# A change to a kernel

A Trainium2 kernel in Tile. Each change is traced through the code before it is run; then its result is given, and at the end why.

## The inputs

From the reference program:

~~~python
D_MODEL = 1024
BATCH = 1
SEQ = 512
DEPTH = 2
BRANCH_WIDTH = 512
N_BRANCHES = 3
SWA_Q_HEADS = 8
SWA_KV_HEADS = 2
SWA_GROUP = SWA_Q_HEADS // SWA_KV_HEADS
SWA_HEAD_DIM = BRANCH_WIDTH // SWA_Q_HEADS
WINDOW = 128
N_BUCKETS = 32
MAX_DISTANCE = 128
CONV_CHANNELS = BRANCH_WIDTH
CONV_WIDTH = 31
MLA_HEADS = 8
MLA_Q_RANK = 256
MLA_KV_RANK = 128
MLA_NOPE_DIM = 64
MLA_ROPE_DIM = 32
MLA_V_DIM = BRANCH_WIDTH // MLA_HEADS
ROPE_THETA = 10000.0
Q_BLOCK = 128
D_FF = 4 * D_MODEL
EPS = 1e-6
NEG_INF = -1e30
IN_SPLIT_SIZES = (
    SWA_Q_HEADS * SWA_HEAD_DIM,
    SWA_KV_HEADS * SWA_HEAD_DIM,
    SWA_KV_HEADS * SWA_HEAD_DIM,
    2 * CONV_CHANNELS,
    MLA_Q_RANK,
    MLA_KV_RANK,
    MLA_ROPE_DIM,
    N_BRANCHES * D_MODEL,
)
IN_COLS = sum(IN_SPLIT_SIZES)
IN_SPLIT_POINTS = tuple(sum(IN_SPLIT_SIZES[: i + 1]) for i in range(len(IN_SPLIT_SIZES) - 1))
GRID_W = 64
CTX_LEN = 256
F32 = jnp.float32
A_HEADS = 4
A_QK_DIM = 64
A_V_DIM = 2 * A_QK_DIM
def setup_inputs(seed=0):
    out = dict(first_inputs(seed))
    for name, value in second_inputs(seed + 1).items():
        if name != "x":
            out[name + "_2"] = value
    return out
def setup_inputs(seed=0):
    import zlib
    import numpy as np
    out = dict(_drawn_inputs(seed))
    spreads = {}
    factors = {'swa_sinks': 8.0,
     'g_q_norm': 8.0,
     'g_kv_norm': 5.289,
     'b_dw': 2.92,
     'b_conv_ln': 5.789,
     'l0_norm1_2': 4.492,
     'l0_lam_q1_2': 5.845,
     'l0_lam_k1_2': 3.059,
     'l0_lam_q2_2': 8.0,
     'l0_lam_k2_2': 8.0,
     'l0_subln_2': 5.529,
     'l0_w2_f_2': 8.0,
     'l0_w2_b_2': 8.0,
     'l0_a0_2': 8.0,
     'l0_lnx_w_2': 8.0,
     'l0_lnx_b_2': 30.43,
     'l1_norm1_2': 2.926,
     'l1_norm2_2': 3.063,
     'l1_conv_b_2': 28.349,
     'l1_a_log_f_2': 3.648,
     'l1_d_skip_2': 64.0,
     'l1_ssm_norm_2': 25.604,
     'l1_gk_b_f_2': 8.0,
     'l1_gk_b_b_2': 8.0,
     'l1_gla_norm_2': 8.0,
     'l0_norm2_2': 4.138}
    for name, (base, spread) in spreads.items():
        noise = np.random.default_rng([zlib.crc32(name.encode()), seed]).standard_normal(out[name].shape)
        drawn = base * np.exp(spread * noise) if base else spread * noise
        out[name] = __import__('jax').numpy.asarray(drawn.astype(out[name].dtype))
    for name, factor in factors.items():
        out[name] = (out[name] * factor).astype(out[name].dtype)
    return out
~~~

## The kernel

This version passes the check below. Parts that the changes do not touch are left out, as marked.

~~~python
import math
from contextlib import ExitStack
import numpy as np
import concourse.bass as bass
import concourse.tile as tile
from concourse import mybir
F32 = mybir.dt.float32
F32R = mybir.dt.float32r
I32 = mybir.dt.int32
U16 = mybir.dt.uint16
BF16 = mybir.dt.bfloat16
AF = mybir.ActivationFunctionType
# ... lines 13 to 16 left out
P = 128
T = 512
TC = 256
NEG = -1.0e30
EPS = 1e-6
class Build:
# ... lines 23 to 60 left out
    def ch(self, name, dt=F32, n=T, tag="c", p=P):
        return self.tl([p, n], dt, tag, name)
    def tl(self, shape, dt=F32, tag="c", name=None):
# ... lines 64 to 67 left out
    def phase(self, side=None, **bufs):
        kw = {"side": side} if side else {}
        g = self.tc.tile_pool(name=self.nm("phase"), bufs=1, reuse_waits="tile", **kw)
        b = self
        class Ph:
            def __enter__(s):
                s.entry = (g.__enter__(), bufs)
                b.phases.append(s.entry)
                return s
            def __exit__(s, *a):
                b.phases.remove(s.entry)
                return g.__exit__(*a)
            def close(s):
                s.__exit__(None, None, None)
        return Ph()
# ... lines 83 to 121 left out
        g = self.tc.tile_pool(name=self.nm("ps"), bufs=1, space=PSUM, reuse_waits="tile")
# ... lines 123 to 150 left out
    def split(self, src, n=T, scale=None, tag="h", p=P, lo_tag=None):
        nc = self.nc
        hi = self.ch("hi", F32R, n, tag, p=p)
        lo = self.ch("lo", F32R, n, lo_tag or tag, p=p)
# ... lines 155 to 162 left out
    def load_w(self, src, kc, cols=P):
# ... lines 164 to 167 left out
        raw, hi, lo = t("raw", F32, 2), t("whi", F32R, self.wparts), t("wlo", F32R, self.wparts)
# ... lines 169 to 174 left out
        nc.scalar.copy(out=hi, in_=raw)
# ... lines 176 to 179 left out
        t.matmul(ps, w[0], x[0], start=start, stop=False)
        t.matmul(ps, w[0], x[1], start=False, stop=False)
        t.matmul(ps, w[1], x[0], start=False, stop=stop)
    def gemm(self, src, xs, n=T, m=P, w=None, tag="g"):
        kc = len(xs)
        hi, lo = w or self.load_w(src.rearrange("p (k m) -> p k m", k=kc), kc, m)
        ps = self.psum(tag)
# ... lines 187 to 192 left out
        ps = [self.psum("g") for _ in ws]
# ... lines 194 to 201 left out
    def gemm_level(self, ps, ws, xs, n=T, k0=0, kc=None):
        kc = kc or len(xs)
        for k in range(k0, len(xs)):
# ... lines 205 to 208 left out
    def sumsq(self, chunks, n=T, scale=None):
# ... lines 210 to 213 left out
        for i, c in enumerate(chunks[1:]):
# ... lines 215 to 231 left out
    def sums(self, accs, n=T, pst="m"):
        nb = n // P
        ps = self.psum(pst)
        for i, acc in enumerate(accs):
# ... lines 236 to 261 left out
    def bcast(self, r, nb, tag="R", pst="m", to=None):
        nc = self.nc
        ps = self.psum(pst)
        for b in range(nb):
            nc.tensor.matmul(ps[:, b * P:(b + 1) * P], r[:, b:b + 1].to_broadcast([P, P]), self.ident,
                             start=True, stop=True)
        R = to if to is not None else self.ch("R", n=nb * P, tag=tag)
        nc.scalar.copy(out=R, in_=ps[:, :nb * P])
        return R
    def prep_rope(self):
# ... lines 272 to 274 left out
        nc.sync.dma_start(out=pi, in_=A["positions"].to_broadcast([P, T]))
# ... lines 276 to 283 left out
        nc.vector.tensor_scalar(out=k, in0=k, scalar1=MAGIC, scalar2=None, op0=ALU.subtract)
        kh = t("kh")
        nc.vector.tensor_scalar(out=kh, in0=k, scalar1=MAGIC * 2048, scalar2=MAGIC * 2048,
                                op0=ALU.add, op1=ALU.subtract)
        kl = t("kl")
        nc.vector.tensor_tensor(out=kl, in0=k, in1=kh, op=ALU.subtract)
# ... lines 290 to 308 left out
    def prep_bias(self):
# ... lines 310 to 318 left out
        nc.gpsimd.tensor_tensor(out=d, in0=pq.unsqueeze(2).to_broadcast([P, 4, P]), in1=pk, op=ALU.subtract)
# ... lines 320 to 327 left out
        for b in range(4):
            nc.sync.dma_start(out=bd[b].rearrange("h q k -> q h k"),
                              in_=neg.unsqueeze(1).to_broadcast([P, 8, 256]))
# ... lines 331 to 342 left out
        for k in range(3):
            rb.append(self.sm("rb", 32, "rb", bufs=3, dt=BF16))
            nc.vector.tensor_copy(out=rb[k], in_=rest)
            if k < 2:
                r = self.sm("rr", 32, "rr", bufs=2)
                nc.vector.tensor_tensor(out=r, in0=rest, in1=rb[k], op=ALU.subtract)
# ... lines 349 to 352 left out
        for i in range(8):
            pb = self.psum("sc")
            for j in range(4):
                ps = self.psum("m")
                for g in range(4):
                    q = 32 * j + 8 * g + i
                    nc.tensor.matmul(ps[32 * g:32 * g + 32], idr[:, q:q + 1].to_broadcast([P, 32]), bkr,
# ... lines 360 to 368 left out
                for k, w in enumerate(rb):
# ... lines 370 to 383 left out
    def mul_out(self, ps, R, tag="c", n=T, p=P):
# ... lines 385 to 387 left out
    def layer_first(self, l, x, accs, hs, follow, extra):
        nc, A = self.nc, self.A
        W = lambda name, i: A[name][l, i]
        with self.phase(**MIX1):
# ... lines 392 to 397 left out
        with self.phase(u2=32, mraw=3, macc=2):
# ... lines 399 to 430 left out
        cq, _ = self.gemm_group([W("w_in", 8 + c) for c in range(2)], hs, ws=self.ws if l == 0 else None)
        R, _ = self.rstd(hacc, 1024, EPS)
        cq = [self.mul_out(ps, R) for ps in cq]
        ckv = self.mul_out(self.gemm(W("w_in", 10), hs), R)
        ps = self.gemm(A["w_kpe"][l], hs, m=32)
# ... lines 436 to 466 left out
        for _ in branch(1, yb):
            pass
        return ms
    def mlp(self, hs, acc, up, down, x, after, n=T):
        nc = self.nc
        for qd in range(4):
# ... lines 473 to 482 left out
                us.append(self.split(u, n=n, tag="u2"))
                yield
            for c in range(8):
                ps = self.gemm(down(qd * 8 + c), us, n=n)
                nc.vector.tensor_tensor(out=x[c], in0=ps[:, :n], in1=x[c], op=ALU.add)
                if qd == 3:
                    after(c)
                yield
    def tok_major(self, src, p=P, nb=4, tag="c"):
        nc = self.nc
        ps = self.psum("m")
        for b in range(nb):
            nc.tensor.transpose(ps[:, b * p:(b + 1) * p], src[:, b * P:(b + 1) * P], self.ident[:p, :p])
        o = self.ch("tok", n=nb * p, tag=tag)
        nc.scalar.copy(out=o, in_=ps[:, :nb * p])
        return o.rearrange("p (b f) -> p b f", b=nb)
# ... lines 499 to 523 left out
        ps = self.psum("m")
        nc.tensor.matmul(ps, self.ones, s, start=True, stop=True)
# ... lines 526 to 530 left out
        R, _ = self.rstd(acc, 512, EPS)
# ... lines 532 to 549 left out
    def mla(self, l, cq, ckv, kpe, out):
# ... lines 551 to 557 left out
        qs = [self.split(cq[c], scale=gq[:, c:c + 1], tag="y1") for c in range(2)]
        Rk, rk = self.rstd(self.sumsq([ckv]), 128, EPS)
        ks = [self.split(ckv, scale=gk[:, 0:1], tag="y1")]
        sw = self.shuffle16(kpe, 32)
        k1 = self.ch("k1", p=32)
        nc.vector.tensor_tensor(out=k1, in0=kpe, in1=self.cosT[:32], op=ALU.mult)
        nc.vector.tensor_tensor(out=sw, in0=sw, in1=self.sinT[:32], op=ALU.mult)
        nc.vector.tensor_tensor(out=k1, in0=k1, in1=sw, op=ALU.add)
# ... lines 566 to 568 left out
        for b in range(4):
            ps = self.psum("g")
            s = slice(b * P, (b + 1) * P)
            self.mm3(ps, (ks[0][0][:, s], ks[0][1][:, s]), (whi, wlo), True, True)
# ... lines 573 to 575 left out
        for hp in range(4):
            if hp % 2 == 0:
                ps = self.gemm(W("w_qup", 4 + hp // 2), qs)
# ... lines 579 to 587 left out
            ps = self.gemm(W("w_qup", hp), qs)
# ... lines 589 to 593 left out
            ps = self.gemm(W("w_kup", hp), ks)
            for i in range(2):
                rows = slice(64 * i, 64 * i + 64)
                nc.vector.tensor_tensor(out=kh[i][0:64], in0=ps[rows], in1=Rk[rows], op=ALU.mult)
                nc.scalar.copy(out=kh[i][64:96], in_=k1)
            yps = self.psum("y")
            for i in range(2):
                h = 2 * hp + i
                pT = [self.ch("pT", tag="pT") for _ in range(4)]
                for qb in range(4):
                    n = (qb + 1) * P
                    ps = self.psum("sc")
                    nc.tensor.matmul(ps[:, :n], qh[i][0:96, qb * P:n], kh[i][0:96, 0:n], start=True, stop=True)
                    self.softmax_causal(ps, n, rq[:, qb:qb + 1])
                    pr = self.pr
                    tp = self.psum("tr")
                    for kb in range(qb + 1):
                        nc.tensor.transpose(tp[:, kb * P:(kb + 1) * P], pr[:, kb * P:(kb + 1) * P], self.ident)
                    for kb in range(qb + 1):
                        nc.scalar.copy(out=pT[kb][:, qb * P:n], in_=tp[:, kb * P:(kb + 1) * P])
# ... lines 614 to 638 left out
    def swa(self, l, q, kk, v, out):
# ... lines 640 to 643 left out
        for b in range(4):
            nk = 1 if b == 0 else 2
            N = nk * P
            k0 = 0 if b == 0 else (b - 1) * P
            yps = self.psum("y")
            for g in range(2):
# ... lines 650 to 652 left out
                S = self.tl([P, 4, 256], F32, "S")
                for pr in range(2):
                    ps = self.psum("sc")
                    for i in range(2):
                        c = 2 * pr + i
                        nc.tensor.matmul(ps[:, i * N:(i + 1) * N], q[c][rows, b * P:(b + 1) * P],
                                         kk[rows, k0:k0 + N], start=True, stop=True)
                    nc.vector.tensor_tensor(out=S[:, 2 * pr:2 * pr + 2, :N],
                                            in0=ps[:, :2 * N].rearrange("p (i n) -> p i n", i=2),
                                            in1=bias[:, 2 * pr:2 * pr + 2, 256 - N:], op=ALU.add)
                m = self.sm("m", 4, "sw4")
                nc.vector.tensor_reduce(out=m, in_=S[:, :, :N], axis=AX.X, op=ALU.max)
# ... lines 665 to 669 left out
                nc.vector.tensor_tensor(out=es, in0=sk, in1=m, op=ALU.subtract)
                nc.scalar.activation(out=es, in_=es, func=AF.Exp)
                sums = self.sm("sums", 4, "sw4")
                for c in range(4):
                    nc.scalar.activation(out=S[:, c, :N], in_=S[:, c, :N], func=AF.Exp, bias=nm[:, c:c + 1],
# ... lines 675 to 678 left out
                for c in range(4):
                    nc.scalar.activation(out=S[:, c, :N], in_=S[:, c, :N], func=AF.Copy, scale=r[:, c:c + 1])
# ... lines 681 to 690 left out
            for c in range(4):
                nc.scalar.copy(out=yhi[c][:, sl], in_=yps[:, c * P:(c + 1) * P])
                nc.vector.tensor_tensor(out=ylo[c][:, sl], in0=yps[:, c * P:(c + 1) * P],
                                        in1=yhi[c][:, sl].bitcast(F32), op=ALU.subtract)
# ... lines 695 to 701 left out
    def condition(self):
        nc = self.nc
        cs = self.const.tile([P, 8, 2], F32, name="cs")
# ... lines 705 to 712 left out
        nc.vector.tensor_tensor(out=cs, in0=th.rearrange("p (c s) -> p c s", s=2),
                                in1=cc.rearrange("p (c s) -> p c s", s=2), op=ALU.mult)
        self.cs = cs
    def mod(self, i):
# ... lines 717 to 722 left out
        for r in range(6):
            ns = 2 if i == 0 or r < 2 else 1
            acc = [self.ch("macc", n=1024, tag="macc") for _ in range(ns)]
            for k in range(8):
                rw = self.ch("mraw", n=1024, tag="mraw")
                nc.sync.dma_start(out=rw, in_=self.A[f"mod_w{i}"][r, k])
                for s in range(ns):
                    if k == 0:
                        nc.scalar.mul(acc[s], rw, self.cs[:, k, s:s + 1])
                    else:
                        nc.vector.scalar_tensor_tensor(out=acc[s], in0=rw, scalar=self.cs[:, k, s:s + 1], in1=acc[s],
# ... lines 734 to 740 left out
            st = self.ch("mst", n=256, tag="tmp")
            nc.scalar.copy(out=st, in_=ps[:, :256])
            ps = self.psum("tr")
            for hf in range(2):
                nc.tensor.transpose(ps[:, hf * P:(hf + 1) * P], st[:, hf * P:(hf + 1) * P], self.ident)
# ... lines 746 to 774 left out
        ps = self.sums(accs)
# ... lines 776 to 783 left out
    def affine(self, x, n, gs, R, sh, tag, pool=None):
        nc = self.nc
        out = []
        for c in range(8):
            out.append((self.ch("hi", F32R, n, tag), self.xtile(n, F32R, pool) if pool else self.ch("lo", F32R, n, tag)))
        def make(cols=slice(0, n)):
            for c in range(8):
                hi, lo = (t[:, cols] for t in out[c])
# ... lines 792 to 795 left out
                nc.vector.scalar_tensor_tensor(out=lo, in0=t, scalar=sh[:, c:c + 1], in1=hi.bitcast(F32),
                                               op0=ALU.add, op1=ALU.subtract)
        return out, make
    def context(self, md):
# ... lines 800 to 802 left out
        ph = self.phase(side="right", hc=8).__enter__()
        step, accs, _ = self.follow(xc, TC)
# ... lines 805 to 816 left out
    def layer_even(self, x, accs, px, md, stages):
        nc, A = self.nc, self.A
        xd = self.dram.tile([8, P, T], F32, name="xd")
        for c in range(8):
            nc.sync.dma_start(out=xd[c], in_=x[c])
        hc, pc = self.ctx0
# ... lines 823 to 829 stand in the diff
                    first = self.diff_inputs(0, hl, hc)
                with self.banks(g=2, sc=2, tr=1, y=1):
                    oa = self.diff_attention(first, hl, hc)
                    ft = {}
                    feats = self.rwkv_features(ft, hl, hc)
                    for _ in range(EARLY):
# ... lines 836 to 838 left out
            with self.phase(**RWE):
# ... lines 840 to 843 left out
                late = self.phase(side="right", **RWL).__enter__()
                with self.phase(**RWP), self.banks(**RWB):
# ... lines 846 to 855 left out
    def out_proj(self, xd, oa, ob, tail, late, md, r1):
        nc = self.nc
        W = self.A["l0_w_out"]
        with self.phase(h=16), self.banks(g=4, z=2, mm=2):
# ... lines 860 to 874 left out
            for _ in self.gemm_level(first, ws, hl, k0=7):
                pass
            more = self.phase(hc=16, R=1, tmp=2).__enter__()
# ... lines 878 to 900 left out
        return x, xc, px, wp, [st[1] for st in steps]
    def mlp2(self, i, x, xc, accs, md, pre=None):
        nc, A = self.nc, self.A
        both = xc is not None
        with self.phase(h=16, hc=16, R=2, tmp=3, u2=16, u2c=16), self.banks(g=6, m=1):
# ... lines 906 to 920 left out
            def up(e):
# ... lines 922 to 925 left out
                for j in range(4):
# ... lines 927 to 930 left out
                    for s, (_, n) in enumerate(streams):
# ... lines 932 to 936 left out
            def down(e, us):
                st = [(us[s], streams[s][1]) for s in range(len(streams))]
                ws = []
                order = [(c, s) for c in range(8) for s in range(len(st))]
                if e == 7 and both:
                    order[8:] = [(c, s) for s in range(2) for c in range(4, 8)]
                for c, s in order:
# ... lines 944 to 947 left out
                    xs, n = st[s]
# ... lines 949 to 962 left out
            return [st[1] for st in steps]
    def diff_inputs(self, h, hl, hc):
        nc, A = self.nc, self.A
        streams = [(hl, T), (hc, TC)]
        N = TC + T
        W = [A["l0_w_in"][part * 4 + h] for part in range(3)]
        if h == 0:
            self.axial = [self.ch("ax", tag="ax") for _ in range(2)]
            for i, t in enumerate(self.axial):
# ... lines 972 to 975 left out
        qk = []
        for part in range(2):
            pl, pc = (pls[part], pcs[part]) if h == 0 else self.gemm2(W[part], streams)
            t = self.ch("qk", n=N, tag="q2")
            nc.scalar.copy(out=t[:, 0:TC], in_=pc[:, :TC])
            u = self.ch("u", tag="tmp")
            nc.scalar.copy(out=u, in_=pl)
            sw = self.shuffle16(u)
# ... lines 984 to 990 stand in the diff
        nc.scalar.copy(out=u[:, 0:TC], in_=pc[:, :TC])
        nc.vector.tensor_copy(out=u[:, TC:], in_=pl)
        for b0, nb in ((0, 2), (2, 4)):
            tp = self.psum("tr")
            for b in range(nb):
                nc.tensor.transpose(tp[:, b * P:(b + 1) * P], u[:, (b0 + b) * P:(b0 + b + 1) * P], self.ident)
            nc.scalar.copy(out=v[:, b0:b0 + nb, :], in_=tp[:, :nb * P].rearrange("p (b f) -> p b f", b=nb))
        return qk[0], qk[1], v
    def diff_attention(self, first, hl, hc):
# ... lines 1000 to 1004 left out
        ps = self.psum("m")
# ... lines 1006 to 1009 left out
        nc.vector.tensor_tensor(out=nlam, in0=ex[:, 1:2], in1=ex[:, 0:1], op=ALU.subtract)
# ... lines 1011 to 1013 left out
        N = TC + T
        outs = []
        for h in range(4):
            q, k, v = first if h == 0 else self.diff_inputs(h, hl, hc)
            o = self.ch("oa", n=N, tag="oa")
            for qb in range(6):
                nk = 2 if qb < 2 else 6
                n = nk * P
                pm = []
                for mp in range(2):
                    rows = slice(64 * mp, 64 * mp + 64)
# ... lines 1025 to 1032 stand in the diff
                    p = self.ch("p", n=N, tag="pp")
                    sm = self.sm("sum", 1)
                    nc.scalar.activation(out=p[:, :n], in_=ps[:, :n], func=AF.Exp, bias=m, scale=0.125, accum_out=sm)
                    r = self.sm("rec", 1)
                    nc.vector.reciprocal(out=r, in_=sm)
                    pm.append((p, r))
# ... lines 1039 to 1043 left out
                wT = self.ch("wT", n=N, tag="wT")
                for k0 in range(0, nk, 4):
                    k1 = min(nk, k0 + 4)
                    tp = self.psum("tr")
                    for kb in range(k0, k1):
                        nc.tensor.transpose(tp[:, (kb - k0) * P:(kb - k0 + 1) * P], p0[:, kb * P:(kb + 1) * P], self.ident)
                    nc.scalar.copy(out=wT[:, k0 * P:k1 * P], in_=tp[:, :(k1 - k0) * P])
                yp = self.psum("y")
                for kb in range(nk):
                    nc.tensor.matmul(yp[:, :P], v[:, kb, :], wT[:, kb * P:(kb + 1) * P], start=kb == 0, stop=kb == nk - 1)
                nc.vector.tensor_copy(out=o[:, qb * P:(qb + 1) * P], in_=yp[:, :P])
            for s, n in ((slice(0, TC), TC), (slice(TC, N), T)):
# ... lines 1056 to 1085 left out
    def wide(self, fn, n=768, tag="g"):
        out = []
        for lo in range(0, n, 512):
            hi = min(n, lo + 512)
            ps = self.psum(tag)
            fn(ps[:, :hi - lo], lo, hi)
            out.append((ps, lo, hi))
        return out
    def head_stat(self, sq, nb=6, mul=1.0, add=0.0, floor=None, tag="f"):
        nc = self.nc
        ps = self.psum("mm")
# ... lines 1097 to 1100 left out
        ps = ps[:, 0:64 * nb:32]
# ... lines 1102 to 1108 left out
        nc.scalar.copy(out=rb.rearrange("p (x t) -> p x t", t=64), in_=r.unsqueeze(2).to_broadcast([P, 2 * nb, 64]))
        def fn(ps, lo, hi):
            for b in range(lo // P, hi // P):
                nc.tensor.matmul(ps[:, b * P - lo:(b + 1) * P - lo], rb[:, b * P:(b + 1) * P], self.ident,
# ... lines 1113 to 1115 left out
    def rwkv_start(self, ft, feats):
        nc = self.nc
        N = 768
        self.bones = self.cvec("bones")
        self.rowm = self.cvec("rowm")
        self.scan1 = one = self.ch("scan1", BF16, n=N, tag="one")
# ... lines 1122 to 1133 left out
        for _ in feats:
# ... lines 1135 to 1148 left out
    def rwkv(self, ft, pairs, preps):
        nc = self.nc
        self.tt = [self.tl([P, 4, P], F32, "Tt", "Tt") for _ in range(RWL["Tt"])]
        self.bd = [self.tl([P, 4, 4, 16], F32, "B", "B") for _ in range(RWP["B"])]
# ... lines 1153 to 1158 left out
    def rwkv_drive(self, pairs, preps, prep, post):
# ... lines 1160 to 1167 left out
        def step(key):
            try:
                next(run[key])
            except StopIteration as e:
                del run[key]
# ... lines 1173 to 1176 left out
        def rounds():
            nonlocal nxt, started, rnd
            while len(out) < 4:
# ... lines 1180 to 1187 left out
                    started += 1
                for n in sorted(grp):
                    c, gi, d = groups[n]
                    if gi == 0 or (c, d, gi - 1) in S:
                        if c not in ys:
                            ys[c] = self.ch("y", n=768, tag="y3" if c < 3 else "feat"), set()
                        run["c", n] = self.rwkv_chain(d, order[d][gi], grp.pop(n), S.get((c, d, gi - 1)), *ys[c])
                rnd += 1
                keys = sorted(run, key=lambda k: ("cptq".index(k[0][0]), k[1]))
                cs, i = [k for k in keys if k[0] == "c"], 0
                for key in list(keys):
                    if key[0] == "t":
                        i += 1
                        if i > 1 and RWI[min(i, 4)]:
                            j = keys.index(key)
                            keys[j:j] = cs
                for key in keys:
                    if key not in run or key != ("q", 3) and rnd % RWR.get(key[0], 1):
                        continue
                    fin, val = step(key)
                    if not fin:
                        continue
                    kind, n = key
                    if kind == "prep":
                        pairs[n] = val
# ... lines 1213 to 1230 left out
    def lora(self, w, x, rows, c, fn):
        nc = self.nc
        def mm(ps, lo, hi):
            nc.tensor.matmul(ps, w[rows, c * P:(c + 1) * P], x[rows, lo:hi], start=True, stop=True)
        for ps, lo, hi in self.wide(mm, 768, "mm"):
            fn(ps[:, :hi - lo], slice(lo, hi))
    def rwkv_prep(self, c, ft):
        nc = self.nc
        r, k, v, wa, one = ft[c], ft[4 + c], ft[8 + c], ft[12], self.scan1
        N = 768
        TT = nc.vector.tensor_tensor
# ... lines 1242 to 1244 left out
        F = lambda name, tag="f": self.ch(name, n=N, tag=tag)
        hb = self.sm("hb", 6, "hb", bufs=2)
        for i, nm in enumerate(("l0_w0_f", "l0_w0_b", "l0_a0")):
# ... lines 1248 to 1269 left out
        for ps, lo, hi in (yield from self.head_stat(t, floor=1e-24)):
            TT(out=kk[:, lo:hi], in0=ps[:, :hi - lo], in1=kk[:, lo:hi], op=ALU.mult)
# ... lines 1272 to 1276 left out
        TT(out=k, in0=k, in1=t, op=ALU.mult)
        yield
        TS(out=a, in0=a, scalar1=0.5, scalar2=0.5, op0=ALU.mult, op1=ALU.add)
        TT(out=a, in0=a, in1=kk, op=ALU.mult)
        yield
        return r, k, v, kk, a, L
    def rwkv_post(self, c, pr, gd, y):
        nc = self.nc
        N = 768
        TT = nc.vector.tensor_tensor
# ... lines 1287 to 1291 left out
        t = self.ch("t", n=N, tag=tag)
        self.dump(f"ywkv_{c}", y)
        for ps, lo, hi in self.wide(lambda ps, lo, hi: nc.tensor.matmul(ps, self.bones, y[:, lo:hi], start=True, stop=True),
                                    N, "mm"):
            STT(out=y[:, lo:hi], in0=ps[:, :hi - lo], scalar=-1.0 / 64, in1=y[:, lo:hi], op0=ALU.mult, op1=ALU.add)
# ... lines 1297 to 1299 left out
        for ps, lo, hi in (yield from self.head_stat(t, mul=1.0 / 64, add=64e-5, tag=tag)):
            TT(out=y[:, lo:hi], in0=ps[:, :hi - lo], in1=y[:, lo:hi], op=ALU.mult)
# ... lines 1302 to 1305 left out
        for ps, lo, hi in self.wide(lambda ps, lo, hi: nc.tensor.matmul(ps, self.bones, t[:, lo:hi], start=True, stop=True),
                                    N, "mm"):
            TT(out=v[:, lo:hi], in0=ps[:, :hi - lo], in1=v[:, lo:hi], op=ALU.mult)
        yield
        TT(out=y, in0=y, in1=v, op=ALU.add)
        yield
        self.lora(self.cvec("l0_g2"), gd, slice(0, P), c,
                  lambda ps, s: TT(out=v[:, s], in0=ps, in1=y[:, s], op=ALU.mult))
# ... lines 1314 to 1317 left out
    def rwkv_group(self, d, g, n, r, k, v, kk, ka, L):
        nc = self.nc
        TT = nc.vector.tensor_tensor
# ... lines 1321 to 1331 left out
        nc.scalar.copy(out=ge, in_=G[:, :, 64 if d == 0 else 0])
        AR = self.ar[n % RWN[0]]
        for e in range(2):
            rows = slice(64 * e, 64 * e + 64)
            TT(out=AR[rows, :, 0, e, :], in0=V4(kk)[rows], in1=G[rows, :, prev], op=ALU.mult)
            TT(out=AR[rows, :, 1, e, :], in0=V4(r)[rows], in1=G[rows, :, now], op=ALU.mult)
        BK = self.tl([P, 4, 2, 64], F32, "bk", "BK")
        TT(out=BK[:, :, 0, :], in0=V4(ka), in1=Gi, op=ALU.mult)
        TT(out=BK[:, :, 1, :], in0=V4(k), in1=Gi, op=ALU.mult)
# ... lines 1341 to 1343 left out
        for j2 in range(2):
# ... lines 1345 to 1348 left out
            TT(out=Mh[:, 2 * j2:2 * j2 + 2].rearrange("p j a e t -> p j (a e t)"),
               in0=ps.rearrange("p (x t) -> p x t", x=2), in1=mk.unsqueeze(1).to_broadcast([P, 2, 256]), op=ALU.mult)
# ... lines 1351 to 1353 left out
        blocks = lambda t: t.rearrange("p (x c) -> p x c", x=4)
# ... lines 1355 to 1361 left out
        nc.scalar.copy(out=TV, in_=msk("i32").unsqueeze(1).to_broadcast([P, 4, 32]))
        D = self.tl([P, 4, P], F32, "D")
        nc.scalar.copy(out=D, in_=self.ident.unsqueeze(1).to_broadcast([P, 4, P]))
        N0 = self.tl([P, P], F32, "n0")
        nc.vector.transpose(out=N0, in_=NV.rearrange("p j t -> p (j t)"))
        def update(lev, data):
            w = 1 << lev
            m = msk(f"m{d}{lev}").rearrange("p (b k w) -> p b k w", b=4, w=w).bitcast(U16)
            mv = msk(f"v{d}{lev}").rearrange("p (k w) -> p k w", w=w).bitcast(U16)
# ... lines 1371 to 1373 left out
            bs = slice(0, 4) if lev < 4 else slice(d, 4, 2)
            sh = [P, 4, 4 if lev < 4 else 2, k, w]
            nc.vector.copy_predicated(out=dv[:, :, bs], mask=m[:, bs].unsqueeze(1).to_broadcast(sh),
                                      data=data.unsqueeze(2).to_broadcast(sh))
            nc.vector.copy_predicated(out=tv, mask=mv.unsqueeze(1).to_broadcast([P, 4, k, w]), data=data)
        update(0, N0.rearrange("p (j k z w) -> p j k z w", j=4, z=2, w=1)[:, :, :, d, :])
        yield
        jm = blocks(msk("jm"))
        for lev in range(1, 6):
            w = 1 << lev
            ps = self.psum("lv")
            nc.tensor.transpose(ps[:, 384:512], TV.rearrange("p j t -> p (j t)"), self.ident)
            W = NV if lev < 5 else AV[:, :, 32 * (1 - d):32 * (2 - d)]
            for j in range(4):
                nc.tensor.matmul(ps[32 * j:32 * j + 32, 0:64], W[:, j, :], half(D[:, j, :], d, w),
                                 start=True, stop=True, skip_group_check=True)
            if lev == 5:
                break
            Tt = self.tl([P, P], F32, "tt")
            nc.scalar.copy(out=Tt, in_=ps[:, 384:512])
            B = self.bd[self.nbd % len(self.bd)]
            self.nbd += 1
            if lev in RWV:
                TT(out=B, in0=blocks(ps[:, 0:64]).unsqueeze(2).to_broadcast([P, 4, 4, 16]),
                   in1=jm[:, :, 0:16].unsqueeze(1).to_broadcast([P, 4, 4, 16]), op=ALU.mult)
            else:
                for j in range(4):
                    rows = slice(32 * j, 32 * j + 32)
                    nc.scalar.copy(out=B[rows, :, j, :], in_=blocks(ps[rows, 0:64]))
            yield
            for b in range(4):
                nc.tensor.matmul(ps[32 * b:32 * b + 32, 64:128], Tt[:, 32 * b:32 * b + 32],
                                 B[:, b].rearrange("p j c -> p (j c)"), start=True, stop=True, skip_group_check=True)
            update(lev, ps[:, 64:128].rearrange("p (j k w) -> p j k w", j=4, w=w))
            yield
        Bs = self.tl([P, 64], F32, "bs")
        nc.scalar.copy(out=Bs, in_=ps[:, 0:64])
        B = self.tl([P, 2, 4, 32], F32, "B5")
        TT(out=B, in0=half(ps[:, 384:512], 1 - d, 32).unsqueeze(2).to_broadcast([P, 2, 4, 32]),
           in1=jm.unsqueeze(1).to_broadcast([P, 2, 4, 32]), op=ALU.mult)
# ... lines 1414 to 1416 left out
        for b in range(4):
            rows = slice(32 * b, 32 * b + 32)
            nc.scalar.copy(out=Tt[rows, :, rows], in_=blocks(F[rows]))
        yield
        for e in range(2):
            rows = slice(64 * e + 32 * d, 64 * e + 32 * d + 32)
            nc.tensor.matmul(ps[rows, 128:256], Bs[:, 32 * e:32 * e + 32], B[:, e].rearrange("p j c -> p (j c)"),
                             start=True, stop=True, skip_group_check=True)
            c0 = 64 * e + 32 * (1 - d)
            nc.scalar.copy(out=Tt[rows, :, c0:c0 + 32], in_=blocks(ps[rows, 128:256]))
        q3 = lambda ps: ps.rearrange("p (j t) -> p j t", j=4)
        ps = self.psum("mm")
# ... lines 1429 to 1431 left out
        nc.scalar.copy(out=KBt, in_=q3(ps))
        UV = self.tl([P, 4, 2, 64], F32, "uv", "UV")
        ps = self.psum("mm")
# ... lines 1435 to 1440 left out
    def rwkv_chain(self, d, g, grp, S, y, done):
        nc = self.nc
        TT = nc.vector.tensor_tensor
        gs, AR, Mh, Tt, KBt, UV = grp
        for j in (range(4) if d == 0 else range(3, -1, -1)):
# ... lines 1446 to 1477 left out
            if (g, j) in done:
                TT(out=yc, in0=yp, in1=yc, op=ALU.add)
# ... lines 1480 to 1482 left out
            Sn = self.tl([P, 64], F32, "st", "S")
# ... lines 1484 to 1487 left out
            S = Sn
            yield
        return S
    def layer_odd(self, x, xc, accs, px, md, stages):
# ... lines 1492 to 1496 left out
        outer = self.phase(xs=4, z=4, g=4).__enter__()
        with self.phase(B=2, xtok=2, Btok=1, k=2, PQ=4, X=1, tok=1, one=1, cv=1), self.phase(C=2, q=2):
            self.consts("cv4")
            ph = self.phase(side="right", h=8).__enter__()
            with self.phase(side="right", hc=8, tmp=4, raw=3, R=1, dtr=2), self.banks(g=4, m=1, tr=2):
# ... lines 1502 to 1505 left out
            ps = self.phase(cb=2, cv=1, sw=5, shs=2, xw=2, sst=9, tmp=2, R=1, ssq=1).__enter__()
            with self.banks(g=2, tr=1, r=2, y=2, s=1):
# ... lines 1508 to 1514 left out
                with self.phase(side="right", R=2, ssq=4, **{f"{t}{c}": n for t, n in GLA.items() for c in range(2)}):
# ... lines 1516 to 1522 left out
                    with self.phase(h=8), self.weights():
# ... lines 1524 to 1533 left out
        with self.phase(R=2, tmp=4), self.banks(m=2):
# ... lines 1535 to 1553 left out
        step, accs, _ = self.follow(x)
# ... lines 1555 to 1586 left out
    def odd_features(self, f, hl, hc):
# ... lines 1588 to 1590 left out
        N = 768
# ... lines 1592 to 1597 left out
        def conv(i):
# ... lines 1599 to 1609 left out
            o = self.ch("xbc", tag="xs" if i < 4 else "B" if both else "C")
# ... lines 1611 to 1618 left out
        def both(i, dst):
            pl, pc = self.gemm2(Wt[i], [L, C])
            nc.scalar.copy(out=dst[:, 0:TC], in_=pc[:, :TC])
            nc.scalar.copy(out=dst[:, TC:N], in_=pl)
        for i in range(8):
            conv(i)
            yield
            if i in (2, 3):
                k.append(self.ch("k", n=N, tag="k"))
                both(12 + i, k[-1])
                yield
            if i == 3:
                f["vtok"] = vtok = self.tl([P, 6, 512], F32, "xtok", "vtok")
            if i >= 4:
                t = self.ch("v", n=N, tag="raw")
                both(12 + i, t)
                self.to_tokens(t, list(range(6)), vtok, (i - 4) * P)
                yield
        f.update(xs=xbc[:4], B=xbc[4:6], C=xbc[6:], k=k)
    def odd_prep(self, f):
        nc = self.nc
        TT = nc.vector.tensor_tensor
        TS = nc.vector.tensor_scalar
        STT = nc.vector.scalar_tensor_tensor
        N = 768
        dtr, gdr = f["dtr"], f["gdr"]
        self.one128 = self.ch("one", BF16, n=N, tag="one")
# ... lines 1646 to 1650 left out
        f["X"] = X = self.tl([P, N], F32, "X", "X")
        nc.gpsimd.memset(X, 0.0)
        ls = self.tl([P, 4, N], F32, "xtok", "ls")
        f["PQ"] = PQ = [[self.ch("PQ", n=N, tag="PQ") for _ in range(2)] for _ in range(2)]
# ... lines 1655 to 1663 left out
        rows = slice(0, 40)
        l = self.ch("l", n=N, tag="raw")
        nc.scalar.activation(out=l[rows], in_=dtr[rows], func=AF.Abs)
        nc.scalar.activation(out=l[rows], in_=l[rows], func=AF.Exp, scale=-1.0)
        for i, (c, d) in enumerate(cd):
# ... lines 1669 to 1677 left out
        nc.scalar.copy(out=X[64:104], in_=dtr[rows])
        TS(out=dtr[rows], in0=dtr[rows], scalar1=na[rows], scalar2=None, op0=ALU.mult)
        for d, r0 in enumerate((0, 32)):
            self.scan128(X, dtr, slice(r0, r0 + 8), d == 1)
        yield
        for i, (c, d) in enumerate(cd):
            pq = PQ[c][d]
            STT(out=pq, in0=pq, scalar=0.0, in1=ls[:, i], op0=ALU.min, op1=ALU.subtract)
# ... lines 1686 to 1689 left out
        self.to_tokens(X, list(range(6)), tok, 0)
        es = self.sm("es", 96, "es", bufs=1)
        nc.vector.memset(es, 0.0)
        for d, r0 in enumerate((0, 32)):
            rows = slice(r0, r0 + 8)
            ends = X[rows].rearrange("p (j t) -> p j t", t=P)[:, :, 127 if d == 0 else 0]
            TT(out=es[rows, d * 48:(d + 1) * 48].rearrange("p (h j) -> p h j", j=6),
               in0=ends.unsqueeze(1).to_broadcast([8, 8, 6]),
               in1=self.ident[rows, r0:r0 + 8].unsqueeze(2).to_broadcast([8, 8, 6]), op=ALU.mult)
        ps = self.psum("m")
        nc.tensor.matmul(ps[:, :96], self.ones, es, start=True, stop=True)
        en = self.sm("en", 96, "en", bufs=1)
        nc.scalar.copy(out=en, in_=ps[:, :96])
# ... lines 1703 to 1707 left out
        for d in range(2):
# ... lines 1709 to 1712 left out
            TT(out=w3[:, :, d, :], in0=w3[:, :, d, :], in1=tok[:, :, 64 + 32 * d:72 + 32 * d], op=ALU.mult)
# ... lines 1714 to 1739 left out
    def swish(self, ps, n=T, tag="tmp"):
# ... lines 1741 to 1753 left out
    def to_tokens(self, src, blocks, dst, c0, tag="tr", b1=0):
        nc = self.nc
        for b0 in range(0, len(blocks), 4):
            bs = blocks[b0:b0 + 4]
            ps = self.psum(tag)
            for i, b in enumerate(bs):
# ... lines 1760 to 1762 left out
    def ssd(self, f):
        nc = self.nc
        TT = nc.vector.tensor_tensor
        TS = nc.vector.tensor_scalar
        STT = nc.vector.scalar_tensor_tensor
        X, tok, xtok, Btok, xs, Bf, Cf = (f[k] for k in ("X", "tok", "xtok", "Btok", "xs", "B", "C"))
# ... lines 1769 to 1771 left out
        for g in range(2):
# ... lines 1773 to 1777 left out
            for d in range(2):
                TT(out=cb[d].rearrange("p (j t) -> p j t", t=P), in0=ps.rearrange("p (j t) -> p j t", t=P),
                   in1=self.cvec("ssdF" if d == 0 else "ssdB").unsqueeze(1).to_broadcast([P, 4, P]), op=ALU.mult)
            yield
            st, S = {}, [None, None]
            for i in range(5):
                for d in range(2):
                    j = ([0, 1, 2, 3, 4] if d == 0 else [1, 0, 5, 4, 3])[i]
                    xw = self.tl([P, 4, 64], F32, "xw")
                    TT(out=xw, in0=xtok[:, j, g * 256:(g + 1) * 256].rearrange("p (h q) -> p h q", q=64),
                       in1=w3[:, j, d, 4 * g:4 * g + 4].unsqueeze(2).to_broadcast([P, 4, 64]), op=ALU.mult)
# ... lines 1789 to 1791 left out
                    Sn = self.tl([P, 4, 64], F32, "sst" if i else "shs", "st")
# ... lines 1793 to 1795 left out
                    else:
                        TT(out=Sn, in0=S[d], in1=ev[:, d, 4 * g:4 * g + 4, j].unsqueeze(2).to_broadcast([P, 4, 64]),
                           op=ALU.mult)
                        TT(out=Sn, in0=p3, in1=Sn, op=ALU.add)
                    S[d] = Sn
                    if i:
                        st[d, i - 1 if d == 0 else 4 - i] = Sn
                    yield
            for c in (2 * g, 2 * g + 1):
                yp = self.psum("y")
                for e in range(2):
                    h = 2 * c + e
                    rows = slice(64 * e, 64 * e + 64)
                    for d in range(2):
                        R = self.psum("r")
                        nc.tensor.matmul(R, self.ident[:, 32 * d + h:32 * d + h + 1].to_broadcast([P, P]), X[:, TC:],
# ... lines 1812 to 1825 left out
                        TT(out=Ct, in0=Ct, in1=Cf[g], op=ALU.mult)
                        TT(out=E, in0=E, in1=cb[d], op=ALU.mult)
                        yield
                        for j in range(4):
# ... lines 1830 to 1832 left out
                            nc.tensor.matmul(yp[rows, s], st[d, j][:, h % 4, :], Ct[:, s],
# ... lines 1834 to 1836 left out
                TT(out=y, in0=y, in1=f["z"][c], op=ALU.mult)
# ... lines 1838 to 1841 left out
            for i, t in enumerate(pair):
# ... lines 1843 to 1845 left out
    def gla(self, c, f):
        nc = self.nc
        TT = nc.vector.tensor_tensor
        STT = nc.vector.scalar_tensor_tensor
        N = 768
        PQ, vtok, q, k, g = f["PQ"][c], f["vtok"], f["q"][c], f["k"][c], f["g"]
        outs = f.setdefault("od", {})
        IT = 1.0 / 16.0
        st = {}
        for d in range(2):
# ... lines 1856 to 1858 left out
            kh = self.ch("kh", n=N, tag=f"wide{c}")
            TT(out=kh.rearrange("p (j t) -> p j t", t=P), in0=end.to_broadcast([P, 6, P]), in1=p3, op=ALU.subtract)
            nc.scalar.activation(out=kh, in_=kh, func=AF.Exp, scale=IT)
            TT(out=kh, in0=kh, in1=k, op=ALU.mult)
            yield
            kt = self.tl([P, 6, P], F32, f"ktok{c}")
            self.to_tokens(kh, list(range(6)), kt, 0)
# ... lines 1866 to 1868 left out
            S = None
            for i, j in enumerate([0, 1, 2, 3, 4] if d == 0 else [1, 0, 5, 4, 3]):
                ps = self.psum("s")
                for e in range(2):
                    rows = slice(64 * e, 64 * e + 64)
                    nc.tensor.matmul(ps[rows, :P], kt[:, j, rows], vtok[:, j, (2 * c + e) * P:(2 * c + e + 1) * P],
# ... lines 1875 to 1880 left out
                S = Sn
                if i:
                    st[d, i - 1 if d == 0 else 4 - i] = Sn
# ... lines 1884 to 1888 left out
        def products(kt, qt, mask, first):
            for e in range(2):
# ... lines 1891 to 1897 left out
                else:
                    nc.vector.copy_predicated(
                        out=att[e].rearrange("p (j t) -> p j t", t=P),
                        mask=mask.bitcast(I32).unsqueeze(1).to_broadcast([P, 4, P]),
                        data=ps.rearrange("p (j t) -> p j t", t=P))
        for li, b in enumerate((64, 32, 16, 8, 4, 2, 1)):
# ... lines 1904 to 1907 left out
            if b > 1:
                dl = [self.ch("dl", tag=f"gw{c}") for _ in range(2)]
                for t, src, mid in ((dl[0], Pf, Pm), (dl[1], Qb, Qm)):
                    TT(out=t.rearrange("p (n x) -> p n x", x=2 * b), in0=src.rearrange("p (n x) -> p n x", x=2 * b),
                       in1=mid.to_broadcast([P, nb, 2 * b]), op=ALU.subtract)
# ... lines 1913 to 1916 left out
            else:
                for hf, src, mid in ((1, Pf, Pm), (0, Qb, Qm)):
                    TT(out=V(qd)[:, :, hf], in0=V(src)[:, :, hf], in1=mid.to_broadcast([P, nb, b]), op=ALU.subtract)
                nc.scalar.activation(out=qd, in_=qd, func=AF.Exp, scale=IT)
            TT(out=qd, in0=qd, in1=q, op=ALU.mult)
            if b > 1:
                TT(out=kd, in0=kd, in1=kl, op=ALU.mult)
# ... lines 1924 to 1927 left out
        q2 = self.ch("q2", tag=f"gw{c}")
        nc.scalar.mul(q2, q, 2.0)
        yield
        products(kl, q2, self.ident, False)
        qs = []
        for d in range(2):
            t = self.ch("qs", tag=f"gw{c}")
            nc.scalar.activation(out=t, in_=(Pf, Qb)[d], func=AF.Exp, scale=IT)
            TT(out=t, in0=t, in1=q, op=ALU.mult)
            qs.append(t)
        yield
        ys = []
        for e in range(2):
# ... lines 1941 to 1943 left out
            for j in range(4):
                s = slice(j * P, (j + 1) * P)
                nc.tensor.matmul(yp[:, s], vtok[:, 2 + j, h * P:(h + 1) * P], att[e][:, s], start=True, stop=False)
                nc.tensor.matmul(yp[:, s], st[0, j][rows], qs[0][rows, s], start=False, stop=False)
                nc.tensor.matmul(yp[:, s], st[1, j][rows], qs[1][rows, s], start=False, stop=True)
# ... lines 1949 to 1952 left out
        Rs, _ = self.rstds([self.sumsq([y]) for y in ys], 128, EPS, tag="r")
        for e, (y, R) in enumerate(zip(ys, Rs)):
            h = 2 * c + e
            STT(out=y, in0=y, scalar=self.cvec("l1_gla_norm"), in1=R, op0=ALU.mult, op1=ALU.mult)
            TT(out=g[h], in0=y, in1=g[h], op=ALU.mult)
            outs[h] = g[h]
    def main(self, stages=("first", "second")):
# ... lines 1960 to 1964 left out
        with self.phase(cv=1):
# ... lines 1966 to 1973 left out
    def first(self, x, cv2, stages):
        nc, A = self.nc, self.A
        with self.small(), self.phase(**HOLD1), self.banks(g=3, m=1, sc=2, tr=1, y=1):
# ... lines 1977 to 2006 left out
MIX1 = {"c": 12, "y1": 8, "y2": 8, "u": 4, "gate": 2, "qh": 8, "pT": 4, "pr": 2,
        "bias": 1, "S": 1}
MOD_STEPS = 102, 70
CONV_RATE, SWA_STEPS, REST_STEPS = (0.3, 0.6, 1.45), 11.5, 18
IN_STEPS, BIAS_STEPS, CTX_STEPS = 13.7, 39.7, 12
# ... lines 2012 to 2017 stand in the diff
RWP = dict(y3=2, grp=3, bk=3, av=3, nv=3, tv=3, D=3, n0=1, tt=3, bs=2, B=3, B5=1)
RWL = dict(mh=5, kbt=5, uv=5, Tt=6, ge=6, ar=5)
RWC = dict(st=5, zs=6)
TAIL_STEPS = 50
RWV = ()
RWI = (0, 0, 0, 0, 0)
CV_OFF, CV_COLS, MSK = {}, {}, {}
def _pm(v):
    v = np.asarray(v)
    return np.ascontiguousarray(v.reshape(-1, P).T)
def _tiles(w, cols):
    w = np.asarray(w)
    K = w.shape[0]
    out = [w[:, c].reshape(K // P, P, len(c)).transpose(1, 0, 2).reshape(P, -1) for c in cols]
# ... lines 2032 to 2041 left out
def host_arrays(I):
# ... lines 2043 to 2154 left out
    st = (i64[:, None] < i64[None, :]).astype(np.float32)
    inc = st + np.eye(64)
# ... lines 2157 to 2163 left out
    for d, (x, y) in enumerate(((st, inc), (st.T, inc.T))):
# ... lines 2165 to 2171 left out
    mc.append(("jm", np.kron(np.eye(4), np.ones((32, 32)))))
# ... lines 2173 to 2215 left out
~~~

## The check

Each version is built for the chip and then run in the instruction-level simulator with its race detector on. The run must end, and the outputs must be finite and agree with the reference within bounds. A version can fail by a data race, a semaphore race, a deadlock, NaN or inf, wrong values, a read of memory that it has not written, or a refusal by the build. The simulator fills memory that was never written with NaN and refuses most reads of bytes that still belong to an earlier tile. Tile gives a tile its slot at its first write; tiles of one tag take their slots in the order in which the code first writes them, while other ready work may be reordered; a deadlock over slots is found when the kernel is built.

## Change 1, to the kernel above

~~~diff
--- before.py
+++ after.py
@@ -823,7 +823,7 @@
         with self.phase(feat=14, oa=4, cv=1, **RWC):
             self.consts("cv3")
             ph = self.phase(side="right", h=8, R=2, tmp=3, raw2=2, ssq=1).__enter__()
-            with self.phase(q2=4, vtok=1, pp=3, wT=1, ax=2):
+            with self.phase(**DAT):
                 with self.banks(g=6, m=1, tr=1):
                     hl, r1 = self.adaln_twice(x, accs, self.gf, self.cvec("l0_norm1"), md[:, 0, 1, :], md[:, 0, 0, :],
                                               "h", pool=px.pool)
@@ -984,7 +984,15 @@
             nc.vector.tensor_tensor(out=u, in0=u, in1=self.axial[0], op=ALU.mult)
             nc.vector.tensor_tensor(out=sw, in0=sw, in1=self.axial[1], op=ALU.mult)
             nc.vector.tensor_tensor(out=t[:, TC:], in0=u, in1=sw, op=ALU.add)
-            qk.append(t)
+            st = [self.ch("st", F32R, N, "q4") for _ in range(2)]
+            lo = self.ch("lo", F32R, N, "q4") if part else None
+            for m, (own, other) in enumerate(((slice(0, 64), slice(64, 128)), (slice(64, 128), slice(0, 64)))):
+                nc.scalar.copy(out=st[m][own], in_=t[own])
+                nc.vector.tensor_tensor(out=(lo[own] if part else st[m][other]), in0=t[own],
+                                        in1=st[m][own].bitcast(F32), op=ALU.subtract)
+                if part:
+                    nc.sync.dma_start(out=st[m][other], in_=st[m][own])
+            qk.append((st, lo))
         pl, pc = self.gemm2(W[2], streams)
         v = self.tl([P, 6, P], F32, "vtok")
         u = self.ch("vf", n=N, tag="raw2")
@@ -1025,8 +1033,9 @@
                     ps = self.psum("sc", 1024)
                     for k0 in range(0, n, 512):
                         k1 = min(n, k0 + 512)
-                        nc.tensor.matmul(ps[:, k0:k1], q[rows, qb * P:(qb + 1) * P], k[rows, k0:k1],
-                                         start=True, stop=True)
+                        qs = q[0][mp][:, qb * P:(qb + 1) * P]
+                        nc.tensor.matmul(ps[:, k0:k1], qs, k[0][mp][:, k0:k1], start=True, stop=False)
+                        nc.tensor.matmul(ps[:, k0:k1], qs[rows], k[1][rows, k0:k1], start=False, stop=True)
                     m = self.sm("m", 1)
                     nc.vector.tensor_reduce(out=m, in_=ps[:, :n], axis=AX.X, op=ALU.max, negate=True)
                     nc.vector.tensor_scalar(out=m, in0=m, scalar1=0.125, scalar2=None, op0=ALU.mult)
@@ -2012,6 +2021,7 @@
 RWB = dict(mm=3, lv=3, z=2)
 GLA = dict(wide=1, ktok=1, gst=8, ghs=1, att=2, gw=4)
 ODD_RATE, ODD_STEPS, OUT_STEPS = 4, 32, 40
+DAT = dict(q2=1, q4=7, vtok=1, pp=3, wT=1, ax=2)
 RWN, RWS, RWR = (5, 3), 2, {"prep": 3, "q": 2}
 RWE = dict(f=9, fl=1, one=1, msk=1)
 EARLY = 4
~~~

### Trace

1. The hunks, in the diff's order.
 - `layer_even`: the phase with `q2=4` now takes `**DAT`.
 - `diff_inputs`: after `t` (tag `q2`) is rotated, tiles of tag `q4`, F32R, [128, 768], are filled: two `st` for part 0, and two `st` plus one `lo` for part 1. Half tiles are filled by a ScalarE copy, a VectorE subtract and, for part 1, a DMA on the sync queue. The returned item becomes `(st, lo)`.
 - `diff_attention`: one K=64 matmul becomes a K=128 matmul and a K=64 matmul accumulating into the same `sc` columns.
 - Constants: `DAT` has `q2=1, q4=7`, and the other tags are unchanged.

2. Name and timing of `DAT`. It is a module-level name defined next to `GLA` and `RWN`, and it is read when `layer_even` runs. The use follows the definition, as it does for `**RWC`. That closes.

3. Do the slots of `q2` still suffice with one? Trip part=0: `t` is written by the copy of `pc` and by the add on `t[:, TC:]`. It is then read by two copies and two subtracts, after which nothing reads it, since `qk.append((st, lo))` does not keep it. Trip part=1: the new `t` needs the slot, and all readers of the old one stand earlier in the code. None of those readers needs anything written later. No cycle arises from the printed lines.

4. Do seven `q4` slots suffice? Each head takes 2 + 3 = 5.
 - Head 0 takes slots 0 to 4.
 - Head 1 part 0 takes slots 5 and 6. Its part 1 needs three more, which come from head 0's tiles.
 - Head 0's last readers are the matmuls of qb=5, mp=1. They precede `self.diff_inputs(1, ...)` in the code and do not depend on it.
 - Heads 2 and 3 repeat the pattern, and after head 3 no more are taken.
 
 No deadlock follows. The `lo` tile is first written inside the m=0 trip after `st[0]`, while `st[1]` is first written at m=1. First-write order is therefore st0, lo, st1, which is harmless because all three fit.

5. Space. A [128, 768] tile of 4-byte elements takes 3072 bytes per partition. Before the change, 4 × 3072 = 12288. After it, 8 × 3072 = 24576, a growth of 12288 bytes. The enclosing phases include `xtile` pools, weights and constants whose sizes stand in left-out lines, so the total cannot be formed.

6. Is every byte of the new tiles written before it is read?
 - Part 0, m=0: the copy fills `st[0][0:64]` and the subtract fills `st[0][64:128]`.
 - Part 0, m=1: the copy fills `st[1][64:128]` and the subtract fills `st[1][0:64]`.
 - Part 1, m=0: the copy fills `st[0][0:64]`, the subtract fills `lo[0:64]`, and the DMA fills `st[0][64:128]`.
 - Part 1, m=1: the mirror image, with `lo[64:128]` completing `lo`.
 
 All 768 columns are named each time, because neither `t[own]` nor `st[m][own]` has a column slice. No unwritten read exists.

7. Are the engine operands legal? The subtract reads `t[own]` and `st[m][own].bitcast(F32)`. Both start at the same partition, 0 or 64, so the rule about two SBUF inputs in different quadrants is met. The output may start 64 partitions away: `nc.scalar.copy(out=kh[i][64:96], in_=k1)` moves from partition 0 to 64 on ScalarE, and the `mla` line `out=kh[i][0:64], in0=ps[rows]` moves 64 rows on VectorE. Writing F32R from VectorE or ScalarE is an engine conversion, and `split` builds its F32R pair from the same kind of tile.

8. Is the arithmetic right? Write q = qh + ql and k = kh + kl. For mp=0, `q[0][0]` holds qh in rows 0 to 63 and ql in rows 64 to 127, and `k[0][0]` holds kh in both halves. The K=128 product is qh·kh + ql·kh. The second matmul takes `qs[rows]`, which is qh, with `k[1][rows]`, which is kl. Only ql·kl is lost, as in the three-product form of `mm3`. For mp=1, the rows 64 to 127 hold qh and kl, so the same sum results. The values are sound.

9. PSUM groups. For n=768, trip k0=0 writes 512 columns, one bank, with `start=True, stop=False` and then `start=False, stop=True`. Trip k0=512 writes 256 columns in the next bank. For n=256 there is one trip. The starting matmul covers all 128 output partitions and exactly the same columns, so the second one finds the bits set and adds. The groups are opened and closed in turn. At mp=1 the second matmul uses only rows 64 to 127 of the array after a full-height one into the same bank. The Trainium skill warns of concurrent writes by different row tiles of one tiling mode into one bank, but it does not say how a full-height matmul followed by a half-height one behaves. That is left as a small doubt.

10. The DMA: `nc.sync.dma_start(out=st[m][other], in_=st[m][own])`.
 - Shapes: [64, 768] to [64, 768], disjoint partitions of one tile, with dim 0 stepping partitions on both sides. These are legal.
 - Order: Tile orders it after the ScalarE copy and before the matmul.
 - Dtype: both sides are slices of `self.ch("st", F32R, N, "q4")`. The source is not bitcast and neither is the destination.
 
 Is this a plain copy, the two dtypes being equal? The Trainium skill's page "DMA: Bandwidth & Descriptors" says otherwise. A float32r source is taken as float32, so a DMA with a float32r destination is always a cast, and a cast during DMA is available only when GpSimd issues it. The same page says this split is enforced at build time. The queue here is `nc.sync`, which is HWDGE.

11. Could some line avoid that path? The branch `if part:` holds at part=1, and the loop `for part in range(2)` reaches it for every head, the first time in `self.diff_inputs(0, hl, hc)`. No condition on stage or shape in `diff_inputs` guards it. Among the printed lines, `mod` loads `mraw`, an F32 tile, and `prep_rope` loads `pi`. `load_w` keeps an F32 `raw` and converts with `nc.scalar.copy(out=hi, in_=raw)`. None of the printed sync DMAs has a destination that is visibly F32R. The suspicion stands: the DMA would be refused while the kernel is being constructed.

12. Remaining readers of the returned tuple: `q, k, v = first if h == 0 else ...` hands `(st, lo)` to `q[0][mp]`, `k[0][mp]` and `k[1][rows]`, and `q[1]`, which is None, is never indexed. The printed code has no other use of `qk`.

13. Weighing. Slots, coverage, the score sums and the accumulation flags hold on the printed lines. The certain fault is the HWDGE DMA with a float32r destination, which counts as a cast and is met at build time before any simulation. The 12 KiB growth is a second possible cause of the same kind, and the mixed-height accumulation comes only later. The forecast is that the build refuses the kernel at the new `dma_start`.

Verdict before the run: the build refuses it (chance of passing: 10 in 100).

### Result

The version was refused by the build.

~~~text
ValueError: only gpsimd can initiate dmas that cast (dtypes that differ, or float32r to float32r), but attempted to cast in_=AP(tensor=Tile(name='st_3029_13965', shape=VecI64([128, 768]), dtype=dt.float32r, base_partition=0, manual_sbuf_range=None, manual_base_name=None, donated_from=None), offset=0, ap=[[768, 64], [1, 768]], const_val=None, runtime_checks=(), dep_tracking_offset=None) to out=AP(tensor=Tile(name='st_3029_13965', shape=VecI64([128, 768]), dtype=dt.float32r, base_partition=0, manual_sbuf_range=None, manual_base_name=None, donated_from=None), offset=49152, ap=[[768, 64], [1, 768]], const_val=None, runtime_checks=(), dep_tracking_offset=None)
  line 1979, in main: x, px = self.second(x, accs, px, stages)
  line 812, in second: x, xc, px, accs = self.layer_even(x, accs, px, self.md[0], stages)
  line 830, in layer_even: first = self.diff_inputs(0, hl, hc)
  line 994, in diff_inputs: nc.sync.dma_start(out=st[m][other], in_=st[m][own])
~~~

## Trying a fix

Steps 10 and 11 found this: `st_3029_13965` is float32r on both sides, offset 49152 = 64 × 768 starts the other half, and line 994 issues from `nc.sync`. For the other half, ScalarE repeats its copy of `t[own]`, without bitcast or GpSimd DMA.

~~~diff
--- before.py
+++ after.py
@@ -992,5 +992,5 @@
                                         in1=st[m][own].bitcast(F32), op=ALU.subtract)
                 if part:
-                    nc.sync.dma_start(out=st[m][other], in_=st[m][own])
+                    nc.scalar.copy(out=st[m][other], in_=t[own])
             qk.append((st, lo))
         pl, pc = self.gemm2(W[2], streams)
~~~

The refused DMA is gone. The same conversion of the same values gives both halves the same high part, and the 64-partition move resembles the copy of `k1` in `mla`. `t` has one more reader, still before the next first write of its `q2` slot, so no cycle arises. The build stopped before the 12288 bytes of extra space and the mixed-height accumulation were tested; space is the larger risk. Chance of passing: 77 in 100.

The patched version passed the check.

The pass shows that the build accepts the version without the DMA, that the 12288 bytes fit, and that the simulator's checks hold; the patched version was not run on a chip. The patch cures the fault and gives up the DMA queue for this move, which is now ScalarE work. Issuing the DMA from `nc.gpsimd` was not tried. "`t` has one more reader" is false: two more copies read it, one per `m`.

## Why change 1 failed

The deciding rule stands in the message, "only gpsimd can initiate dmas that cast", and on the DMA page of the Trainium skill. Before the change, the printed lines filled float32r tiles by engine writes, as `load_w` does from an F32 `raw`, and `diff_inputs` sent no DMA for its scores. The build refuses the failing version, so no program exists and nothing reaches a chip.

The trace in hindsight. The forecast was right, and by the real cause. Step 10 decided it, with step 11 showing that every head reaches the call. Recounted: 5 `q4` tiles per head, 7 slots, first-write order `st[0]`, `lo`, `st[1]` for part 1, and 24576 − 12288 = 12288 bytes of growth.

Step 5 could not form the space total because it rested on left-out lines. The patched version keeps `DAT` as it was and passes, so the growth fits. The pass also bears out the findings of steps 3 and 4 on slots and of steps 6 and 8 on coverage and scores, with the copies in place of the DMAs that step 6 counted. It settles step 9's doubt about the full-height and half-height matmul pair for the build and the simulator only. One run tested these parts together, none of them alone.

To carry over. When a change adds a DMA that writes a float32r tile, check the issuing queue and the dtype that each side is accessed as: a float32r destination counts as a cast even when the source is float32r too, and only GpSimd may issue it, while an engine copy from the float32 source can write the float32r half without a DMA.
